# A change to a kernel

A Trainium2 kernel in raw Bass. Each change is traced through the code before it is run; then its result is given, and at the end why.

## The inputs

From the reference program:

~~~python
D_MODEL = 1024
BATCH = 1
SEQ = 256
DEPTH = 2
DEC_BATCH = 1
DEC_SEQ = 1024
PAST_LEN = 512
GRID_W = 64
HEAD_DIM = 64
NA_HEADS = 4
NA_KH = 8
NA_KW = 16
DIFF_HEADS = 4
DIFF_QK_DIM = 32
DIFF_V_DIM = 2 * DIFF_QK_DIM
FNET_GROUPS = 4
FNET_GROUP_DIM = 64
SWA_HEADS = 4
SWA_KV_HEADS = 2
SWA_WINDOW = 128
D_FF = 4 * D_MODEL
Q_BLOCK = 128
ROPE_BASE = 10000.0
NORM_EPS = 1e-6
NEG_INF = -1e30
NA_WIDTH = NA_HEADS * HEAD_DIM
DIFF_QK_WIDTH = DIFF_HEADS * 2 * DIFF_QK_DIM
DIFF_WIDTH = DIFF_HEADS * DIFF_V_DIM
FNET_WIDTH = FNET_GROUPS * FNET_GROUP_DIM
SWA_WIDTH = SWA_HEADS * HEAD_DIM
SWA_KV_WIDTH = SWA_KV_HEADS * HEAD_DIM
MIX_WIDTH = NA_WIDTH + DIFF_WIDTH + FNET_WIDTH + SWA_WIDTH
IN_WIDTH = 3 * NA_WIDTH + 2 * DIFF_QK_WIDTH + DIFF_WIDTH + FNET_WIDTH + SWA_WIDTH + 2 * SWA_KV_WIDTH
kernel_name = 'hybrid_diffusion_prefix_trunk_step'
~~~

The reference program's inputs, by name, type and shape:

~~~text
x_prompt: float32 [1, 256, 1024]
x_sample: float32 [1, 1024, 1024]
cache_na_k: float32 [1, 2, 512, 4, 64]
cache_na_v: float32 [1, 2, 512, 4, 64]
cache_diff_k: float32 [1, 2, 512, 4, 64]
cache_diff_v: float32 [1, 2, 512, 4, 64]
cache_swa_k: float32 [1, 2, 512, 2, 64]
cache_swa_v: float32 [1, 2, 512, 2, 64]
c: float32 [1, 1024]
c_ctx: float32 [1024]
w_ada: float32 [2, 1024, 6144]
b_ada: float32 [2, 6144]
norm1_g: float32 [2, 1024]
norm2_g: float32 [2, 1024]
w_in: float32 [2, 1024, 2304]
na_rpb: float32 [2, 4, 15, 31]
diff_lq1: float32 [2, 32]
diff_lk1: float32 [2, 32]
diff_lq2: float32 [2, 32]
diff_lk2: float32 [2, 32]
diff_subln_g: float32 [2, 64]
w_fourier: float32 [2, 256, 256]
swa_sink: float32 [2, 4]
w_out: float32 [2, 1024, 1024]
w_mlp1: float32 [2, 1024, 4096]
w_mlp2: float32 [2, 4096, 1024]
final_g: float32 [1024]
~~~

## The kernel

This version passes the check below. Parts that the changes do not touch are left out, as marked.

~~~python
import math
from collections import namedtuple
from contextlib import ExitStack
import numpy as np
import concourse.bass as bass
from concourse import mybir
F32 = mybir.dt.float32
F32R = mybir.dt.float32r
ALU = mybir.AluOpType
ACT = mybir.ActivationFunctionType
AX = mybir.AxisListType
P = 128
D = 1024
KT = D // P
SEQ, LAT, PAST, DEPTH = 256, 1024, 512, 2
HALF = LAT // 2
TOK = LAT + SEQ
KEYS = LAT + PAST + SEQ
GRID_W, NA_KH, NA_KW = 64, 8, 16
ROWS = LAT // GRID_W
HD = 64
# ... lines 22 to 26 left out
CHUNKS = [(0, 512), (512, 512), (1024, 256)]
NCH = len(CHUNKS)
UW = 256
FS = float(32) ** -0.5
QS = float(HD) ** -0.5
# ... lines 32 to 38 stand in the diff
NADA, NADA1 = 12, 4
def constants():
    c = {}
    eye = np.eye(P, dtype=np.float32)
    i = np.arange(P)
    c["ident"] = eye
# ... lines 45 to 50 left out
    a = 2.0 * np.pi * (np.outer(np.arange(SEQ), np.arange(SEQ)) % SEQ) / SEQ
    c["dft_ctx"] = np.stack([np.cos(a), np.sin(a)]).astype(np.float32) / np.float32(math.sqrt(SEQ * HD))
    a = 2.0 * np.pi * (np.outer(np.arange(HALF), np.arange(HALF + 1)) % LAT) / LAT
# ... lines 54 to 56 left out
    fold = fold.astype(np.float32) / np.float32(math.sqrt(LAT * HD))
# ... lines 58 to 61 left out
    rope = np.zeros((2, 2, P, LAT), np.float32)
    t = np.arange(LAT)
    for kind, d in enumerate((32, HD)):
# ... lines 65 to 67 left out
        for r in range(P):
# ... lines 69 to 71 left out
            rope[kind, 0, r] = np.cos(a)
            rope[kind, 1, r] = np.sin(a) * (-1.0 if j % n < half else 1.0)
    c["rope"] = rope
# ... lines 75 to 97 left out
def attention_jobs():
    jobs, v = [], 0
    for kind, heads in (("B", [(h, s) for h in range(4) for s in range(2)]), ("A", [(h, 0) for h in range(4)]),
                        ("D", [(h, 0) for h in range(4)])):
        for h, s in heads:
            for c in range(NCH):
                jobs.append((kind, h, s, c, v))
            v += 1
    return jobs
def row_pieces(kind, c):
    out = []
    if c == 2:
        return [(t, 0, LAT + PAST, SEQ, None) for t in range(2)]
    for t in range(4):
        tt = 4 * c + t
        if kind == "B":
            out += [(t, s, 512 * s, 512, None) for s in range(3)]
        elif kind == "A":
            k0, n = (0 if tt < 2 else LAT // 2, 256) if at_edge(tt) else ((tt - 2) * P, 320)
            out += [(t, s, k0 + n * s, n, table_col(tt, k0 // GRID_W, False) + n * s) for s in range(2)]
            out += [(t, 2, LAT, PAST, None)]
        else:
            lo, hi = max(tt - 1, 0), min(tt + 1, LAT // P - 1)
            out += [(t, 0, lo * P, (hi - lo + 1) * P, (lo - tt + 1) * P), (t, 1, LAT, PAST, None)]
    return out
def key_steps(kind, c):
    if c == 2:
        return [(LAT + PAST + P * k, 0, SEQ, None) for k in range(2)]
    out = [(LAT + P * k, 0, 512, None) for k in range(PAST // P)]
    for kt in range(LAT // P):
        if kind == "B":
            out.append((kt * P, 0, 512, None))
            continue
        if kind == "A":
            ts = [t for t in range(4) if (kt // 4 == c if at_edge(4 * c + t) else abs(4 * c + t - kt) <= 2)]
        else:
            ts = [t for t in range(4) if abs(4 * c + t - kt) <= 1]
        if ts:
            q0, n = ts[0] * P, len(ts) * P
            tab = kt if kind == "A" else (4 * c + ts[0] - kt + 1) * P
            out.append((kt * P, q0, n, tab))
    return out
def bias_segments(c, kt, q0, n):
    ts = range(4 * c + q0 // P, 4 * c + (q0 + n) // P)
    runs = [[t for t in ts if at_edge(t) == e] for e in (True, False)]
    return [((r[0] - ts[0]) * P, len(r) * P, table_col(r[0], 2 * kt, True)) for r in runs if r]
# ... lines 144 to 149 left out
PIECES = sum(n_pieces(j) for j in range(NJ))
STEPS = sum(n_steps(j) for j in range(NJ))
PIECE0 = [sum(n_pieces(i) for i in range(j)) for j in range(NJ + 1)]
STEP0 = [sum(n_steps(i) for i in range(j)) for j in range(NJ + 1)]
# ... lines 154 to 178 left out
MAXIMA_AT = [piece_slot(PIECE0[j + 1] - 1) for j in range(NJ)]
ROW_AT = [-1 if MAXIMA_AT[j] < 0 and j == 0 else max(MAXIMA_AT[j] + 1, STEP0[j] - ROW_LEAD) for j in range(NJ)]
assert all(ROW_AT[j] < STEP0[j] for j in range(NJ)) and sorted(ROW_AT) == ROW_AT
TAKE_AT = [STEP0[j + 1] + LAG for j in range(NJ)]
def in_groups():
# ... lines 184 to 209 stand in the diff
GROUPS = in_groups()
# ... lines 211 to 229 stand in the diff
        _x["hi"] = _h
# ... lines 231 to 246 stand in the diff
              for w in range(2)]
STRIPS = [[(8, 49, 0, 1, NA_KW), (0, 8, 0, 0, NA_KW), (57, 7, 48, 0, NA_KW)],
          [(7, 49, 0, 1, NA_KW), (0, 7, 1, 1, 8), (56, 8, 49, 1, 8), (0, 16, 0, 0, 8), (48, 16, 56, 0, 8)]]
def check_strips():
    col = np.arange(GRID_W)
    cstart = np.clip(col - NA_KW // 2, 0, GRID_W - NA_KW)
    cmask = (col[None, :] >= cstart[:, None]) & (col[None, :] < cstart[:, None] + NA_KW)
# ... lines 254 to 263 left out
ADD0 = [sum(1 for a in ADDS if a[0] < j) for j in range(NJ + 1)]
HEAD_DMAS = [7 if JOBS[v * NCH][0] == "B" else 4 for v in range(16)]
HEAD_IN = [16 * sum(HEAD_DMAS[u] for u in range(v + 1) if u % 2 == v % 2) for v in range(16)]
HEAD_ALL = [HEAD_IN[14], HEAD_IN[15]]
REST_DMAS = [(0 if JOBS[v * NCH][0] == "B" else 2) + (3 if JOBS[v * NCH][2] == 0 else 0) for v in range(16)]
REST_IN = [16 * sum(REST_DMAS[u] for u in range(v + 1) if u % 2 == v % 2) for v in range(16)]
REST_ALL = [REST_IN[14], REST_IN[15]]
FIRST_D = [j[0] for j in JOBS].index("D")
PAIRS = [v for v in range(NV) if JOBS[v * NCH][0] != "B" and JOBS[v * NCH][1] % 2 == 1]
# ... lines 273 to 276 left out
D_JOBS = [j for j in range(NJ) if JOBS[j][0] == "D"]
T_USES = [sum(1 for i in range(NT) if i % 2 == b) for b in range(2)]
N_USES = [sum(1 for i in range(NN) if i % 2 == b) for b in range(2)]
R_USES = [sum(1 for i in range(NR) if i % 2 == b) for b in range(2)]
# ... lines 281 to 288 left out
NX = 6 * D // NB
# ... lines 290 to 292 left out
CACHE_AT = [g["i"] for g in GROUPS if g["form"] == "cache"]
U_GROUPS = [[g["i"] for g in GROUPS if g["unit"] == u] for u in range(NU_IN)]
LOAD_AT = [{U_GROUPS[u][0]: u + 2 for u in range(NU_IN - 2)} for _ in range(DEPTH)]
LO_AT = [{U_GROUPS[u][3]: u + 2 for u in range(NU_IN - 2)} for _ in range(DEPTH)]
for _t, _u, _at in ((LOAD_AT, 3, 10), (LOAD_AT, 4, U_GROUPS[2][2]), (LO_AT, 2, 9), (LO_AT, 3, U_GROUPS[2][1]),
                    (LO_AT, 4, U_GROUPS[2][7])):
    for _l in range(DEPTH):
        _t[_l] = {i: u for i, u in _t[_l].items() if u != _u}
        _t[_l][_at] = _u
ADA_AT = {U_GROUPS[0][0] + n - 4: n for n in range(NADA1, NADA)}
Temps = namedtuple("Temps", "sq xr std rstd total")
def trunk(nc, I, O):
    ctx = ExitStack()
    ctx.enter_context(nc.allow_non_contiguous_dma(reason="small vectors are laid over the partitions"))
    def sem(name):
        return ctx.enter_context(nc.semaphore(name))
# ... lines 309 to 319 left out
    def put(name, shape, dt=F32):
        ap, cur["c"] = at(name, shape, dt, cur["c"])
        cur["c"] = -(-cur["c"] // 32) * 32
        return ap
# ... lines 324 to 327 left out
    for s in range(3):
        a, o = at(f"w_hi{s}", [P, 2048], F32R, W0 + s * 16384)
        b, _ = at(f"w_lo{s}", [P, 2048], F32R, o)
        w_hi.append(a)
        w_lo.append(b)
    stage, _ = at("stage", [P, 2048], F32, W0 + 3 * 16384)
    ident = put("ident", [P, P])
# ... lines 335 to 362 left out
    temps = [Temps(sq, xr, std, rstd, [sq_sum]), Temps(sq, xr, std, rstd, fin_sum)]
    t16 = [at(f"border{i}", [P, 512], F32, W0 + 2048 * i)[0] for i in range(8)]
    temps.append(Temps(t16[0:2], t16[2:4], t16[4], t16[5:7], [t16[7], rstd[1]]))
    zf = [put(f"zf{i}", [P, 512]) for i in range(2)]
    z_hi = [put(f"z_hi{i}", [P, 512], F32R) for i in range(2)]
# ... lines 368 to 373 stand in the diff
    rp2 = [put(f"rp2{i}", [P, 512]) for i in range(2)]
    zr = [put("zr0", [P, 512])]
    assert cur["c"] <= TMP2
    tmp()
    nx_w = put("nx_w", [P, KT, NX])
# ... lines 379 to 388 left out
    w_hi.append(a)
    w_lo.append(b)
    ada_w = []
    off = H0
    for s in range(4):
        a, off = at(f"ada_w{s}", [P, KT, 512], F32, off)
        ada_w.append(a)
    m_row, _ = at("m_row", [P, 4, 512], F32, TMP2 + 16384)
    ada_h = [at(f"ada_h{i}", [P, KT // 2, 512], F32, W0 + 32768 + 8192 * i)[0] for i in range(2)]
    x_nat, off = at("x_nat", [P, TOK // P, D], F32, W0)
# ... lines 399 to 402 left out
    dft_x, off = at("dft_x", [P, 2, SEQ // P, SEQ], F32, off)
    g_cs, off = at("g_cs", [P, 2, 2, 256], F32, off)
    fc_e, off = at("fc_e", [P, FKT, 256], F32, off)
    fc_x, off = at("fc_x", [P, SEQ // P, 256], F32, off)
# ... lines 407 to 414 left out
    for s in range(2):
        for lst, nm, shp, dt in ((q1, "q1", [P, TOK], F32R), (q2, "q2", [96, TOK], F32R), (k1, "k1", [P, KEYS], F32R),
                                 (k2, "k2", [96, KEYS], F32R), (vv, "vv", [P, KEYS // P, P], F32)):
            a, off = at(f"{nm}_{s}", shp, dt, off)
            lst.append(a)
    NP_RING = 5
    prob = []
    for s in range(NP_RING):
        a, off = at(f"prob{s}", [P, 512], F32, off)
        prob.append(a)
# ... lines 425 to 429 left out
    for s in range(2):
        for lst, nm in ((na_q, "na_q"), (na_k, "na_k")):
            a, off = at(f"{nm}{s}", [P, TABLE], F32, off)
            lst.append(a)
# ... lines 434 to 437 left out
    for s in range(2):
        a, off = at(f"sb{s}", [P, 512], F32, off)
        sb.append(a)
# ... lines 441 to 461 left out
    y_nat, _ = at("y_nat", [P, TOK // P, D], F32, W0)
    bank = ctx.enter_context(nc.psum_tensor("bank", [P, 8, 512], F32))
    def scratch(name, shape):
        return nc.dram_tensor(name, shape, F32).ap()
    s_q = {k: scratch(f"s_q{k}", [2, 256, TOK]) for k in "ABD"}
    s_k = {k: scratch(f"s_k{k}", [2, 256 if k != "D" else P, KEYS]) for k in "ABD"}
    s_v = scratch("s_v", [TOK, 1024])
    s_o = scratch("s_o", [2, D, TOK])
# ... lines 470 to 487 left out
    n_acc = sem("n_acc")
    n_sq, n_squ, n_std, n_rs, n_t, n_hi, n_lo = (sem("n_sq"), sem("n_squ"), sem("n_std"), sem("n_rs"), sem("n_t"),
                                                 sem("n_hi"), sem("n_lo"))
    z_full = sem("z_full")
    zf_rdy, rp_full, rp_1, rp_2, zr_rdy, zhi_rdy, zlo_rdy = (sem("zf_rdy"), sem("rp_full"), sem("rp_1"), sem("rp_2"),
# ... lines 493 to 498 stand in the diff
    f_in = sem("f_in")
    f_flip, f_fold = sem("f_flip"), sem("f_fold")
    f_gp, f_g, f_full, f_ev, f_o, f_hi, f_lo = (sem("f_gp"), sem("f_g"), sem("f_full"), sem("f_ev"), sem("f_o"), sem("f_hi"),
                                                sem("f_lo"))
# ... lines 503 to 525 left out
    def settle(e):
        e.sem_inc(seen, 1)
    def barrier(e, k):
        settle(e)
        e.drain().then_inc(phase, 1)
        e.wait_ge(phase, 5 * k)
        settle(e)
    SLOT_OUT = [2, 3, 0, 1]
    def unit_slot(n, l=0):
        if n < NU_IN:
            return (n + l) % 3
        if n < NU_IN + NU_OUT:
            return SLOT_OUT[n - NU_IN]
        b, down = divmod(n - NU_IN - NU_OUT, 2)
        return 2 if down else b % 2
    def unit_prev(n):
        if n < NU_IN:
            return max(n - 3, 1) if n >= 3 else None
        if n < NU_IN + NU_OUT + 3:
            return None
        return n - 2 if (n - NU_IN - NU_OUT) % 2 else n - 4
    def hi_unit(pool, l, n, slot, prev):
# ... lines 548 to 550 left out
        settle(pool)
# ... lines 552 to 555 left out
    def load_unit(sp, l, n, src):
        sp.wait_ge(wlo_rdy, l * U_LAYER + n + 1)
        sp.dma_start(stage.rearrange("p (k n) -> p k n", k=src.shape[1]), src).then_inc(stage_full, 16)
# ... lines 559 to 577 left out
        c0, n = CHUNKS[c]
# ... lines 579 to 581 left out
    def square_apart(act, nn, c, x, k):
        c0, n = CHUNKS[c]
# ... lines 584 to 586 left out
        elif acc0(nn, c) + max(x - 2, 0):
# ... lines 588 to 603 left out
    def root(act, nn, c):
# ... lines 605 to 607 left out
        act.activation(temps_of(nn).std[:, :n], bank[:, sum_bank(nn, c), :n], ACT.Sqrt, bias=eps_c, scale=1.0 / D
                       ).then_inc(n_std, 1)
    def upper_norm(act, nn, c, k):
        c0, n = CHUNKS[c]
# ... lines 612 to 630 left out
        c0, n = CHUNKS[c]
# ... lines 632 to 642 left out
        c0, n = CHUNKS[c]
# ... lines 644 to 660 left out
    def _(sp):
        for dst, src in ((ident, I["k_ident"]), (cond[:, :, 0], I["c"].rearrange("b (k p) -> p (b k)", p=P)),
                         (cond[:, :, 1], I["c_ctx"].rearrange("(k p) -> p k", p=P)), (ones, I["k_ones"][:, 0:P]),
                         (pair, I["k_pair"])):
            sp.dma_start(dst, src).then_inc(const_in, 16)
        for t in range(TOK // P):
            src = I["x_sample"][0, t * P:(t + 1) * P] if t < LAT // P else I["x_prompt"][0, t * P - LAT:(t + 1) * P - LAT]
            sp.dma_start(x_nat[:, t], src).then_inc(xin[t // 4], 16)
# ... lines 669 to 683 left out
        for dst, src in ((headsum, I["k_headsum"]), (swap, I["k_swap"].rearrange("s p n -> p s n")),
                         (fin_a[:, :, 0], I["final_g"].rearrange("(k p) -> p k", p=P))):
            sp.dma_start(dst, src).then_inc(late_in, 16)
        sp.dma_start(s_ones, I["k_ones"][0:1, :]).then_inc(ones_in, 16)
        for l in range(DEPTH):
# ... lines 689 to 692 left out
            for i, nm in enumerate(("diff_lq1", "diff_lk1", "diff_lq2", "diff_lk2")):
                sp.dma_start(lam_v[:, i], bass.AP(tensor=I[nm].tensor, offset=l * 32, ap=[[0, P], [1, 32]])
# ... lines 695 to 700 left out
            load_unit(sp, l, 0, w_in_v[l, :, :, 0:UW])
            if l == 0:
                sp.wait_ge(xt_full, FT)
                sp.wait_ge(cond_d, 3)
                load_ada_half(NADA1, 0)
                load_ada_half(NADA1, 1)
# ... lines 707 to 712 stand in the diff
                    what, kind, row = g["dst"]
                    dst = (s_q if what == "q" else s_k)[kind]
                    for part, src in ((0, z_hi[s]), (1, z_lo[s])):
                        sp.dma_start(dst[part, row:row + P, g["col"]:g["col"] + g["n"]],
                                     src[:, :g["n"]].bitcast(F32)).then_inc(z_out[s], 16)
# ... lines 718 to 737 stand in the diff
                    if x or l:
                        sp.wait_ge(z_full, l * NG + (CACHE_AT[x - 1] if x else 0) + 1)
                    b = GROUPS[CACHE_AT[x]]
                    sp.dma_start(cache_n, cache_src[b["kind"]][0, l].rearrange("(t p) h d -> p t (h d)", p=P)[
                        :, :, b["row"]:b["row"] + P]).then_inc(cache_in, 16)
                if g["i"] in LOAD_AT[l]:
                    u = LOAD_AT[l][g["i"]]
                    load_unit(sp, l, u, w_in_v[l, :, :, u * UW:(u + 1) * UW])
                if l == 0 and ADA_AT.get(g["i"], 0) > NADA1:
                    load_ada_half(ADA_AT[g["i"]], 0)
                    load_ada_half(ADA_AT[g["i"]], 1)
                if g["form"] == "rope":
                    r = g["ri"]
                    if r == 0:
                        sp.wait_ge(n_lo, l * (2 * NCH * KT) + (NCH * KT + CREDIT))
                        if l:
                            settle(sp)
                            sp.wait_ge(nx_mods, 4)
                    sp.wait_ge(rp_1, l * NR + r + 1)
                    sp.wait_ge(rp_2, l * NR + r + 1)
                    kd = 0 if g["kind"] == "B" else 1
                    sp.dma_start(rope_t[r % 2], I["k_rope"][kd, :, :, g["c"] * 512:(g["c"] + 1) * 512].rearrange(
                        "s p n -> p s n")).then_inc(rope_in[r % 2], 16)
                if g["i"] >= 1:
                    store(GROUPS[g["i"] - 1])
            store(GROUPS[-1])
            if l == 0:
                sp.wait_ge(ones_in, 16)
            for s in range(2):
# ... lines 767 to 772 stand in the diff
                sp.dma_start(fc_n, fc[0:HALF].rearrange("(t p) n -> p t n", p=P)).then_inc(f_in, 16)
                sp.dma_start(fc_r[:, 0:FKT - 1], fc[HALF + 1:LAT + 1 - P].rearrange("(t p) n -> p t n", p=P)).then_inc(f_in, 16)
                sp.dma_start(fc_r[0:P - 1, FKT - 1], fc[LAT + 1 - P:LAT]).then_inc(f_in, 16)
                sp.dma_start(fc_r[P - 1:P, FKT - 1], fc[0:1]).then_inc(f_in, 16)
                sp.dma_start(flip, I["k_flip"]).then_inc(f_in, 16)
                sp.dma_start(fc_h, fc[HALF:HALF + 1]).then_inc(f_in, 16)
                sp.dma_start(fc_x, fc[LAT:TOK].rearrange("(t p) n -> p t n", p=P)).then_inc(f_in, 16)
# ... lines 780 to 785 left out
            def load_head(v):
# ... lines 787 to 790 left out
                S = head_in[b]
                if kind == "B":
                    r0 = h * 64 + half * 32
                    parts_q = [(0, 0), (32, 1), (64, 0)]
                    parts_k = [(0, 0), (32, 0), (64, 1)]
                    for (row, part), (rk, pk) in zip(parts_q, parts_k):
                        sp.dma_start(q1[b][row:row + 32].bitcast(F32), s_q["B"][part, r0:r0 + 32]).then_inc(S, 16)
                        sp.dma_start(k1[b][rk:rk + 32].bitcast(F32), s_k["B"][pk, r0:r0 + 32]).then_inc(S, 16)
                    sp.dma_start(k1[b][96:97].bitcast(F32), ones_row(KEYS)).then_inc(S, 16)
                else:
                    r0 = h * 64
                    rk = h * 64 if kind == "A" else (h // 2) * 64
                    for part in range(2):
                        sp.dma_start(q1[b][part * 64:part * 64 + 64].bitcast(F32), s_q[kind][part, r0:r0 + 64]
                                     ).then_inc(S, 16)
                        sp.dma_start(k1[b][part * 64:part * 64 + 64].bitcast(F32), s_k[kind][0, rk:rk + 64]
                                     ).then_inc(S, 16)
                    sp.dma_start(q2[b][0:64].bitcast(F32), s_q[kind][0, r0:r0 + 64]).then_inc(rest_in[b], 16)
                    sp.dma_start(k2[b][0:64].bitcast(F32), s_k[kind][1, rk:rk + 64]).then_inc(rest_in[b], 16)
            def load_values(v):
                kind, h, half, _, _ = JOBS[v * NCH]
                S, vb = rest_in[v % 2], h % 2
                if half == 0:
                    if h >= 2 or kind != "B":
                        sp.wait_ge(pv_done, l * STEPS + STEP0[(v - 1) * NCH])
                    c0 = {"A": h * 64, "B": 256 + h * 64, "D": 896 + (h // 2) * 64}[kind]
                    cache = {"A": I["cache_na_v"], "B": I["cache_diff_v"], "D": I["cache_swa_v"]}[kind]
                    hk = h // 2 if kind == "D" else h
                    vs = slice(vb * 64, vb * 64 + 64)
                    sp.dma_start(vv[vb][:, 0:8, vs], s_v[0:LAT, c0:c0 + 64].rearrange("(t p) d -> p t d", p=P)
                                 ).then_inc(S, 16)
                    sp.dma_start(vv[vb][:, 8:12, vs], cache[0, l, :, hk].rearrange("(t p) d -> p t d", p=P)
                                 ).then_inc(S, 16)
                    sp.dma_start(vv[vb][:, 12:14, vs], s_v[LAT:TOK, c0:c0 + 64].rearrange("(t p) d -> p t d", p=P)
                                 ).then_inc(S, 16)
# ... lines 826 to 849 left out
            def store_out(kind, h2, c):
# ... lines 851 to 853 left out
                r0 = {"A": 0, "B": 256, "D": 768}[kind] + h2 * P
                sp.wait_ge(ao_l, l * NAO + i + 1)
                for part, src in ((0, ao_hi[s]), (1, ao_lo[s])):
                    sp.dma_start(s_o[part, r0:r0 + P, c0:c0 + n], src[:, :n].bitcast(F32)).then_inc(ao_out[s], 16)
# ... lines 858 to 863 left out
            for v in range(NV):
# ... lines 865 to 867 left out
                if kind == "A" and 1 <= h < 3:
                    sp.wait_ge(s1_max, l * PIECES + PIECE0[v * NCH])
                    settle(sp)
# ... lines 871 to 878 left out
                if v == 1:
                    sp.wait_ge(toe_in, (l + 1) * TOE_DMAS * 16)
                    sp.wait_ge(b_init, l * 4 + 4)
                    settle(sp)
# ... lines 883 to 888 left out
                if v * NCH == FIRST_D:
                    sp.wait_ge(s1_max, l * PIECES + PIECE0[FIRST_D])
                    settle(sp)
                    sp.wait_ge(s2_add, l * NADD + ADD0[FIRST_D])
                    settle(sp)
                if kind == "D" and h < 2:
# ... lines 895 to 900 left out
            store_out("B", 0, 0)
# ... lines 902 to 942 left out
        for t in range(TOK // P):
            sp.wait_ge(y_ev, y_ev_at(t))
            dst = O["y_sample"][0, t * P:(t + 1) * P] if t < LAT // P else O["y_prompt"][0, t * P - LAT:(t + 1) * P - LAT]
            sp.dma_start(dst, y_nat[:, t]).then_inc(y_out, 16)
# ... lines 947 to 949 left out
    def _(pool):
        pool.sem_inc(mhi_rdy, CREDIT)
        pool.sem_inc(rp_2, CREDIT)
        for l in range(DEPTH):
# ... lines 954 to 957 left out
            def turned(g):
                r = g["ri"]
                pool.wait_ge(zf_rdy, l * NR + r + 1)
                pool.wait_ge(rope_in[r % 2], l * R_USES[r % 2] * 16 + (r // 2 + 1) * 16)
                pool.wait_ge(zr_rdy, l * NR + r + 1)
                pool.tensor_tensor(rp2[r % 2], zf[r % 2], rope_t[r % 2][:, 0], ALU.mult).then_inc(rp_2, 1)
            for g in GROUPS:
                if g["i"] and GROUPS[g["i"] - 1]["form"] == "rope":
                    turned(GROUPS[g["i"] - 1])
                if g.get("first_of_unit") and g["unit"] + 2 < NU_IN:
# ... lines 968 to 970 left out
                    elif u == 2:
# ... lines 972 to 976 left out
            def scale(v):
# ... lines 978 to 981 left out
                if kind != "B":
                    done = sum(1 for p in PAIRS if p < v) * NCH
# ... lines 984 to 986 left out
                    settle(pool)
                    pool.tensor_tensor(o_ad[o], raw, rden[o], ALU.mult).then_inc(o_mul, 1)
                elif half == 0:
                    pool.tensor_tensor(o_b[o, h // 2], raw, rden[o], ALU.mult).then_inc(o_mul, 1)
                else:
                    pool.wait_ge(o_mul, l * NV + v)
                    settle(pool)
# ... lines 994 to 996 left out
            for v in range(NV):
                scale(v)
            pool.wait_ge(sn_o, l * 6 + 6)
            pool.wait_ge(ao_l, (l + 1) * NAO)
            for u in range(NU_OUT):
                if u == 1:
                    for s in range(NCH):
                        pool.wait_ge(ao_out[s], (l + 1) * (NAO // NCH) * 32)
                        settle(pool)
                if u == 2:
                    pool.wait_ge(f_o, (l + 1) * NCH * 2)
                n = NU_IN + u
# ... lines 1009 to 1013 left out
            n = NU_IN + NU_OUT
# ... lines 1015 to 1020 left out
            def hidden(b, bb, c):
                n_ = CHUNKS[c][1]
                for m in range(2):
# ... lines 1024 to 1027 left out
                    settle(pool)
                    pool.tensor_scalar(m_hi[buf][:, m, :n_], m_f[m][:, :n_], 1.0, 0.0, ALU.mult, ALU.add
                                       ).then_inc(mhi_rdy, 1)
            def block_(b, bb, last):
                for c in range(NCH):
                    hidden(b, bb, c)
                    if c == 0 and not last:
                        u = NU_IN + NU_OUT + b * 2 + 2
# ... lines 1036 to 1038 left out
                if not last:
                    u = NU_IN + NU_OUT + b * 2 + 3
# ... lines 1041 to 1060 left out
    def _(act):
# ... lines 1062 to 1065 left out
        act.activation(cond_t[:, 0], cond, ACT.Exp, scale=-1.0).then_inc(cond_e, 1)
        def expand(l, h, r, strip):
            row = BR * GRID_W
            o, n, i, st, w = strip
            src = bass.AP(tensor=(I["na_rpb"] if r == 0 else I["na_rpb_rev"]).tensor,
                          offset=(l * 4 + h) * BR * BC + (i - o) + NA_KW - 1, ap=[[BC, BR], [st - 1, n], [1, w]])
            dst = bass.AP(tensor=s_toe.tensor, offset=((l * 4 + h) * 2 + r) * GRID_W * row + o * row + i,
                          ap=[[GRID_W, BR], [row + st, n], [1, w]])
            act.dma_start(dst, src).then_inc(toe_in, 16)
        def copy_rows(n):
# ... lines 1076 to 1080 left out
            act.activation(m_row[0:98, n % 4], bank[0:98, 2 + n % 2 if n < NADA1 else 7, :], ACT.Copy).then_inc(ada_copied, 1)
# ... lines 1082 to 1092 left out
        for l in range(DEPTH):
            def upper(g, src):
                s = g["hi"] % 2
                if g["hi"] >= 2:
                    act.wait_ge(z_out[s], l * T_USES[s] * 32 + (g["hi"] // 2) * 32)
                act.activation(z_hi[s][:, :g["n"]], src[:, :g["n"]], ACT.Copy, scale=g.get("scale", 1.0)
                               if g["form"] != "rope" else 1.0).then_inc(zhi_rdy, 1)
            def evacuate(g):
                act.wait_ge(z_full, l * NG + g["i"] + 1)
                src = bank[:, g["i"] % 4]
                if g["form"] in ("t", "cache"):
                    upper(g, src)
                elif g["form"] == "rope":
                    r = g["ri"]
# ... lines 1107 to 1117 stand in the diff
                    upper(p, zr[0])
            if l == 0:
                root(act, 0, 2)
                for k in range(KT):
                    upper_norm(act, 0, 0, k)
            for k in range(KT):
                upper_norm(act, l * 2, 1, k)
            for g in GROUPS:
# ... lines 1126 to 1150 left out
            def max_row(j):
                kind, _, _, c, v = JOBS[j]
                c0, n = CHUNKS[c]
                r, dst = (96, q1[v % 2]) if kind == "B" else (64, q2[v % 2])
                act.wait_ge(m_rowp, l * NJ + j + 1)
                act.activation(dst[r:r + 1, c0:c0 + n], bank[r:r + 1, 7, :n], ACT.Copy, scale=-1.0).then_inc(m_rdy, 1)
            def exponentials(j, i):
# ... lines 1158 to 1162 left out
                if tab is None:
                    act.wait_ge(s2_full, l * STEPS + si + 1)
                    src = bank[:, 2 + si % 3, :n]
                else:
                    a = ADD_INDEX[(j, i)]
                    act.wait_ge(s2_add, l * NADD + a + 1)
                    src = sb[a % 2][:, :n]
                act.activation(prob[si % NP_RING][:, :n], src, ACT.Exp, scale=FS if kind == "B" else 1.0
# ... lines 1171 to 1180 left out
            def upper_out(idx, src, n):
# ... lines 1182 to 1184 left out
                act.activation(ao_hi[s][:, :n], src, ACT.Copy).then_inc(ao_h, 1)
# ... lines 1186 to 1189 left out
            def take(j):
# ... lines 1191 to 1195 left out
                act.activation(o_raw[v % 2][:, c0:c0 + n], bank[:, 5 + j % 2, :n], ACT.Copy).then_inc(o_free, 1)
            max_row(0)
            for s in range(STEPS + LAG + 1):
# ... lines 1199 to 1203 left out
                if s < STEPS and i == 0 and JOBS[j][0] == "D":
# ... lines 1205 to 1214 left out
            for x in range(2 * NCH):
                n = CHUNKS[x // 2][1]
                act.wait_ge(sn_full, l * 6 + x + 1)
                act.activation(sn_t[x][:, :n], bank[:, x % 2, :n], ACT.Sqrt, bias=eps_c, scale=1.0 / HD).then_inc(sn_std, 1)
            def transformed(x):
                act.wait_ge(f_full, l * 7 + x + 1)
                act.activation(f_ab[x][:, 0:HALF], bank[:, 2 + x], ACT.Copy).then_inc(f_ev, 1)
# ... lines 1222 to 1225 left out
            def upper_fourier(c):
                c0, n = CHUNKS[c]
                for m in range(2):
                    act.wait_ge(f_o, (l * NCH + c) * 2 + m + 1)
                    act.activation(h_hi[:, 4 + m, c0:c0 + n], bank[:, (0 if c == 1 else 6) + m, :n], ACT.Copy).then_inc(f_hi, 1)
# ... lines 1231 to 1234 left out
            for m in range(2):
                act.wait_ge(f_full, l * 7 + 4 + m + 1)
                act.activation(f_col[:, m:m + 1], bank[:, m, 0:1], ACT.Copy).then_inc(f_ev, 1)
# ... lines 1238 to 1242 left out
            for x in range(4):
                act.wait_ge(f_full, l * 7 + 7)
                act.activation(f_ab[x][:, HALF:HALF + SEQ], bank[:, 2 + x, :SEQ], ACT.Copy).then_inc(f_ev, 1)
# ... lines 1246 to 1276 left out
            def row(i):
# ... lines 1278 to 1280 left out
                act.activation(y_nat[:, 4 * c:4 * c + n // P, k * P:(k + 1) * P],
                               bank[:, i % 4, :n].rearrange("p (t f) -> p t f", f=P), ACT.Copy).then_inc(y_ev, 1)
# ... lines 1283 to 1305 left out
    def _(dve):
# ... lines 1307 to 1321 left out
        dve.tensor_copy(ident_r, ident).then_inc(identr_rdy, 1)
# ... lines 1323 to 1338 left out
        for l in range(DEPTH):
# ... lines 1340 to 1370 left out
            def lower(g, src, scale):
                s = g["hi"] % 2
                n = g["n"]
                dve.wait_ge(zhi_rdy, l * NT + g["hi"] + 1)
                dve.scalar_tensor_tensor(out=z_lo[s][:, :n], in0=src[:, :n], scalar=scale, in1=z_hi[s][:, :n].bitcast(F32),
                                         op0=ALU.mult, op1=ALU.subtract).then_inc(zlo_rdy, 1)
            def evacuate(g):
                if g["form"] in ("t", "cache"):
                    lower(g, bank[:, g["i"] % 4], g.get("scale", 1.0))
                if g["i"] and GROUPS[g["i"] - 1]["form"] == "rope":
                    p = GROUPS[g["i"] - 1]
                    r = p["ri"]
                    dve.wait_ge(rp_full, l * NR + r + 1 + CREDIT)
                    dve.wait_ge(rope_in[r % 2], l * R_USES[r % 2] * 16 + (r // 2 + 1) * 16)
                    dve.tensor_tensor(rp1, bank[:, 4 + r % 2], rope_t[r % 2][:, 1], ALU.mult).then_inc(rp_1, 1)
                    dve.wait_ge(rp_1, l * NR + r + 1 + CREDIT)
                    dve.wait_ge(rp_2, l * NR + r + 1 + CREDIT)
# ... lines 1388 to 1435 left out
            def piece(j, p):
# ... lines 1437 to 1446 left out
                src = bank[:, gi % 2, :n]
                if tab is None:
                    dve.tensor_reduce(mp[j % 2][:, t, x:x + 1], src, AX.X, ALU.max).then_inc(s1_max, 1)
# ... lines 1450 to 1596 left out
            def block_(b, bb, last):
# ... lines 1598 to 1604 left out
                if not last:
                    lo_unit(dve, l, NU_IN + NU_OUT + b * 2 + 2, (bb + 1) % 2)
# ... lines 1607 to 1611 left out
                if not last:
                    lo_unit(dve, l, NU_IN + NU_OUT + b * 2 + 3, 2)
# ... lines 1614 to 1663 left out
    def _(pe):
# ... lines 1665 to 1669 left out
        for i in range(FT):
# ... lines 1671 to 1676 left out
            for t in range(nt):
                mm = pe.transpose(bank[:, 4 + i % 2, t * P:(t + 1) * P], x_nat[:, 4 * c + t, k * P:(k + 1) * P], ident)
# ... lines 1679 to 1688 left out
        def columns(n):
            pe.wait_ge(ada_copied, n + 1)
            for j in range(4):
                x = (n * 4 + j) * 2
                mm = pe.matmul(bank[:, 1 if n < NADA1 else 6, x:x + 2], m_row[0:BIAS_ROW + 1, n % 4, j * P:(j + 1) * P],
                               pair[0:BIAS_ROW + 1], start=True, stop=True)
            mm.then_inc(ada_cols, 1)
        for n in range(NADA1):
# ... lines 1697 to 1702 left out
            if n:
                columns(n - 1)
        columns(NADA1 - 1)
        def ada_late(n):
            if n > NADA1:
                columns(n - 1)
# ... lines 1709 to 1719 left out
        for l in range(DEPTH):
            def in_group(g):
                i = g["i"]
                if i >= 4:
                    p = GROUPS[i - 4]
                    if p["form"] == "rope":
# ... lines 1726 to 1738 stand in the diff
                if g.get("first_of_unit"):
                    pe.wait_ge(wlo_rdy, l * U_LAYER + u + 1 + 1)
                s = unit_slot(u, l)
                for k in range(KT):
                    if g["form"] == "n":
                        t = slice(g["t"] * P, (g["t"] + 1) * P)
                        w = slice(k * UW, (k + 1) * UW)
                        x, mm = three(out, h_hi[:, k, t], h_lo[:, k, t], w_hi[s][:, w], w_lo[s][:, w], k == 0, k == KT - 1)
                    else:
                        w = slice(k * UW + g["m"] * P, k * UW + (g["m"] + 1) * P)
# ... lines 1749 to 1751 left out
                    if k == 0 and g.get("first_of_unit"):
                        x.then_inc(w_used, 1)
                mm.then_inc(z_full, 1)
            def swapped(g):
                r = g["ri"]
                pe.wait_ge(zf_rdy, l * NR + r + 1)
                pe.wait_ge(rp_1, l * NR + r + 1)
                pe.matmul(bank[:, 4 + r % 2], swap[:, 0 if g["kind"] == "B" else 1], zf[r % 2], start=True, stop=True
# ... lines 1760 to 1770 left out
            for g in GROUPS:
                if l == 0 and g["i"] - 2 in ADA_AT:
                    ada_late(ADA_AT[g["i"] - 2])
                if l == 0 and g["i"] == U_GROUPS[2][0]:
                    columns(NADA - 1)
                if g["unit"] == 0 and g["m"] == 0:
# ... lines 1777 to 1784 left out
                if GROUPS[g["i"] - 1]["form"] == "rope":
                    swapped(GROUPS[g["i"] - 1])
# ... lines 1787 to 1789 left out
            def piece(j, p):
# ... lines 1791 to 1798 left out
                rows = 96 if kind == "B" else P
# ... lines 1800 to 1810 left out
            def scores(j, i):
# ... lines 1812 to 1823 left out
                if kind == "B":
# ... lines 1825 to 1829 left out
            def values(j, i):
# ... lines 1831 to 1837 left out
                if i == 0 and kind == "D":
                    d = sum(1 for x in JOBS[:j] if x[0] == "D")
# ... lines 1840 to 1843 left out
                pe.matmul(ob[:, q0:q0 + n], vv[h % 2][:, key0 // P], prob[si % NP_RING][:, :n],
                          start=(i == 0 and kind != "D"), stop=(i == len(steps) - 1)).then_inc(pv_done, 1)
# ... lines 1846 to 1915 left out
            for m2 in range(2):
                mixed(bank[:, 6 + m2, :SEQ], m2, lambda x: f_ab[x][:, HALF:HALF + SEQ], True).then_inc(f_o, 1)
            for q, (c, u, m) in enumerate(OUT_GROUPS):
                c0, n = CHUNKS[c]
                s = unit_slot(NU_IN + u)
                if c == 0 and m == 0:
                    pe.wait_ge(wlo_rdy, l * U_LAYER + NU_IN + u + 1 + 1)
# ... lines 1923 to 1947 left out
            def block_(b, bb):
                def up(c):
                    c0, n = CHUNKS[c]
                    s = bb
                    if c == 0:
                        pe.wait_ge(wlo_rdy, l * U_LAYER + b * 2 + (NU_IN + NU_OUT + 1 + 1))
# ... lines 1954 to 1965 left out
                def down(c):
                    n = CHUNKS[c][1]
                    buf = (bb * 3 + c) % 2
                    if c == 0:
                        pe.wait_ge(wlo_rdy, l * U_LAYER + b * 2 + (NU_IN + NU_OUT + 2 + 1))
# ... lines 1971 to 2009 left out
_OUTS = [("y_prompt", (1, SEQ, D)), ("y_sample", (1, LAT, D)), ("o_na_k", (1, DEPTH, SEQ, 4, HD)),
         ("o_na_v", (1, DEPTH, SEQ, 4, HD)), ("o_df_k", (1, DEPTH, SEQ, 4, HD)), ("o_df_v", (1, DEPTH, SEQ, 4, HD)),
         ("o_sw_k", (1, DEPTH, SEQ, 2, HD)), ("o_sw_v", (1, DEPTH, SEQ, 2, HD))]
def kernel(**inputs):
# ... lines 2014 to 2019 left out
    I = {n: nc.dram_tensor("in_" + n, a.shape, F32, kind="ExternalInput").ap() for n, a in arrays.items()}
    O = {n: nc.dram_tensor("out_" + n, shape, F32, kind="ExternalOutput").ap() for n, shape in _OUTS}
# ... lines 2022 to 2024 left out
~~~

## The check

Each version is built for the chip and then run in the instruction-level simulator with its race detector on. The run must end, and the outputs must be finite and agree with the reference within bounds. A version can fail by a data race, a semaphore race, a deadlock, NaN or inf, wrong values, a read of memory that it has not written, or a refusal by the build. The simulator fills memory that was never written with NaN and refuses most reads of bytes that still belong to an earlier tile.

## Change 1, to the kernel above

~~~diff
--- before.py
+++ after.py
@@ -32,7 +32,7 @@
 NU_IN, NU_OUT, NB = W_IN // UW, D // UW, D_FF // UW
 U_LAYER = NU_IN + NU_OUT + 2 * NB
 IN_UNITS = [("t", "A", "q"), ("t", "A", "k"), ("n", "na_v", 0), ("t", "B", "q"), ("t", "B", "k"), ("n", "df_v", 256),
-            ("n", "fc", 512), ("t", "D", "q"), ("s", "D", "k")]
+            ("n", "fc", 512), ("t", "D", "q"), ("t", "D", "kv")]
 BR, BC = 2 * NA_KH - 1, 2 * NA_KW - 1
 CREDIT = 2
 BIAS_ROW = 100
@@ -184,26 +184,43 @@
     gs = []
     caches = [dict(form="cache", kind=kind, row=rows, unit=-1, col=LAT, n=PAST, dst=("k", kind, rows))
               for kind, rows in (("A", 0), ("A", 128), ("B", 0), ("B", 128), ("D", 0))]
-    def columns(u, c):
+    def column(u, c, m):
         form, kind, what = IN_UNITS[u]
         c0, n = CHUNKS[c]
-        for m in range(2 if form == "t" else 1):
-            rope = kind in "BD" and c < 2
-            col = c0 if what == "q" or c < 2 else LAT + PAST
-            gs.append(dict(form="rope" if rope else "t", unit=u, m=m, c=c, n=n, col=col, kind=kind,
-                           scale=QS if (what == "q" and kind != "B") else 1.0, dst=(what, kind, m * P)))
+        g = dict(unit=u, m=m, c=c, n=n)
+        if what == "kv" and m:
+            gs.append(dict(form="v", turn=0, **g))
+            return
+        keys = what != "q"
+        rope = kind in "BD" and c < 2
+        if keys and c == 2:
+            g["turn"] = m * n
+        gs.append(dict(form="rope" if rope else "t", col=LAT + PAST if keys and c == 2 else c0, kind=kind,
+                       scale=QS if (what == "q" and kind != "B") else 1.0, dst=(what[0], kind, m * P), **g))
+    def turned(u, c):
+        gs.append(dict(form="x", unit=u, c=c, n=512))
     for c in range(NCH):
         for u in range(2):
-            columns(u, c)
+            for m in range(2):
+                column(u, c, m)
     for u, (form, kind, what) in enumerate(IN_UNITS):
-        if form in "ts" and u > 1:
+        if form == "t" and 1 < u < NU_IN - 1:
             for c in range(NCH):
-                columns(u, c)
-        if form in "ns" or (form == "t" and what == "k"):
+                for m in range(2):
+                    column(u, c, m)
+        if u == NU_IN - 1:
+            for c in range(2):
+                column(u, c, 1)
+                column(u, c, 0)
+                turned(u, c)
+            column(u, 2, 0)
+            column(u, 2, 1)
+            gs[-1]["turn"] = SEQ
+        if u == NU_IN - 1 or what == "k":
+            turned(u, 2)
+        if form == "n":
             for t in range(TOK // P):
-                if form == "t" and t < LAT // P:
-                    continue
-                gs.append(dict(form="n", unit=u, t=t, n=UW, nform=form))
+                gs.append(dict(form="n", unit=u, t=t, n=UW))
         if 2 <= u < 2 + len(caches):
             gs.append(caches[u - 2])
     return gs
@@ -211,19 +228,27 @@
 for _u in range(NU_IN):
     [g for g in GROUPS if g["unit"] == _u][-1]["last_of_unit"] = True
     [g for g in GROUPS if g["unit"] == _u][0]["first_of_unit"] = True
-_t = _r = _n = 0
+_t = _r = _n = _v = _x = 0
 for _i, _g in enumerate(GROUPS):
     _g["i"] = _i
+    if "turn" in _g:
+        _g["xi"] = _x
+        _g["vi"] = _v
+        _v += 1
     if _g["form"] == "n":
         _g["ni"] = _n
         _n += 1
-    else:
+    elif _g["form"] == "x":
+        _g["xi"] = _x
+        _g["vi"] = _v - 1
+        _x += 1
+    elif _g["form"] != "v":
         _g["ti"] = _t
         _t += 1
     if _g["form"] == "rope":
         _g["ri"] = _r
         _r += 1
-NG, NT, NR, NN = len(GROUPS), _t, _r, _n
+NG, NT, NR, NN, NTURN, NX_IN = len(GROUPS), _t, _r, _n, _v, _x
 _h = 0
 for _i, _g in enumerate(GROUPS):
     for _x in ([_g] if _g["form"] in ("t", "cache") else []) + ([GROUPS[_i - 1]] if _i and GROUPS[_i - 1]["form"] == "rope" else []):
@@ -231,16 +256,18 @@
         _h += 1
 assert _h == NT and GROUPS[-1]["form"] != "rope"
 def n_stores(g):
-    n = 1 if g["nform"] != "t" else 0
-    if g["t"] >= LAT // P:
-        n += 2 if g["nform"] == "s" else (g["unit"] in (1, 2, 4, 5))
-    return n
+    return 1 + (g["t"] >= LAT // P and g["unit"] in (2, 5))
+def n_turned(g):
+    return (3 if g["c"] == 2 else 1) if g["unit"] == NU_IN - 1 else 1
 _b = [0, 0]
 for _g in GROUPS:
     if _g["form"] == "n":
         _g["stored_before"] = _b[_g["ni"] % 2]
         _b[_g["ni"] % 2] += 16 * n_stores(_g)
 N_BYTES = _b
+X_GROUPS = [_g for _g in GROUPS if _g["form"] == "x"]
+X_OUT = [16 * sum(n_turned(g) for g in X_GROUPS[:x + 1] if g["xi"] % 2 == x % 2) for x in range(NX_IN)]
+X_ALL = [max(X_OUT[x] for x in range(NX_IN) if x % 2 == s) for s in range(2)]
 FKT = HALF // P
 F_DMAS = 14
 BIAS_PARTS = [[(a, 0, 1 - a, FULL_ROWS) for a in range(2)] + [(a, INNER0 + (a + w) * GRID_W, 3 + w, NA_KH) for a in range(2)]
@@ -368,6 +395,8 @@
     z_lo = [put(f"z_lo{i}", [P, 512], F32R) for i in range(2)]
     vn = [put(f"vn{i}", [P, UW]) for i in range(2)]
     cache_n = put("cache_n", [P, 4, P])
+    zv = [put(f"zv{i}", [P, 512]) for i in range(2)]
+    xn = [put(f"xn{i}", [P, 512]) for i in range(2)]
     tmp()
     rope_t = [put(f"rope_t{i}", [P, 2, 512]) for i in range(2)]
     rp1 = put("rp1", [P, 512])
@@ -493,6 +522,7 @@
                                                              sem("zr_rdy"), sem("zhi_rdy"), sem("zlo_rdy"))
     z_out = [sem(f"z_out{i}") for i in range(2)]
     vn_rdy = sem("vn_rdy")
+    zv_rdy, xn_rdy, xn_out = sem("zv_rdy"), sem("xn_rdy"), [sem(f"xn_out{i}") for i in range(2)]
     vn_out = [sem(f"vn_out{i}") for i in range(2)]
     rope_in = [sem(f"rope_in{i}") for i in range(2)]
     cache_in = sem("cache_in")
@@ -707,6 +737,25 @@
             load_unit(sp, l, 1, w_in_v[l, :, :, UW:2 * UW])
             cache_src = {"A": I["cache_na_k"], "B": I["cache_diff_k"], "D": I["cache_swa_k"]}
             def store(g):
+                if g["form"] == "v":
+                    return
+                if g["form"] == "x":
+                    x = g["xi"]
+                    S = xn_out[x % 2]
+                    src = xn[x % 2].rearrange("p (t f) -> p t f", t=4 if g["c"] < 2 else 2)
+                    sp.wait_ge(xn_rdy, l * NX_IN + x + 1)
+                    c0, n = CHUNKS[g["c"]]
+                    if g["unit"] == NU_IN - 1:
+                        sp.dma_start(s_v[c0:c0 + n, 896:1024].rearrange("(t p) f -> p t f", p=P),
+                                     src if g["c"] < 2 else src[:, :, P:UW]).then_inc(S, 16)
+                        if g["c"] == 2:
+                            for nm, f in (("o_sw_k", 0), ("o_sw_v", P)):
+                                sp.dma_start(O[nm][0, l].rearrange("(t p) h d -> p t (h d)", p=P), src[:, :, f:f + P]
+                                             ).then_inc(S, 16)
+                    else:
+                        sp.dma_start(O["o_na_k" if g["unit"] == 1 else "o_df_k"][0, l].rearrange(
+                            "(t p) h d -> p t (h d)", p=P), src).then_inc(S, 16)
+                    return
                 if g["form"] != "n":
                     s = g["hi"] % 2
                     sp.wait_ge(zlo_rdy, l * NT + g["hi"] + 1)
@@ -718,20 +767,12 @@
                     return
                 s = g["ni"] % 2
                 sp.wait_ge(vn_rdy, l * NN + g["ni"] + 1)
-                t, form = g["t"], g["nform"]
-                if form != "t":
-                    c0 = 768 if form == "s" else IN_UNITS[g["unit"]][2]
-                    sp.dma_start(s_v[t * P:(t + 1) * P, c0:c0 + UW], vn[s]).then_inc(vn_out[s], 16)
-                name = {1: "o_na_k", 2: "o_na_v", 4: "o_df_k", 5: "o_df_v"}.get(g["unit"])
-                if t >= LAT // P:
+                t, c0 = g["t"], IN_UNITS[g["unit"]][2]
+                sp.dma_start(s_v[t * P:(t + 1) * P, c0:c0 + UW], vn[s]).then_inc(vn_out[s], 16)
+                name = {2: "o_na_v", 5: "o_df_v"}.get(g["unit"])
+                if t >= LAT // P and name:
                     r0 = t * P - LAT
-                    if name:
-                        sp.dma_start(O[name][0, l, r0:r0 + P].rearrange("t h d -> t (h d)"), vn[s]).then_inc(vn_out[s], 16)
-                    if form == "s":
-                        sp.dma_start(O["o_sw_k"][0, l, r0:r0 + P].rearrange("t h d -> t (h d)"), vn[s][:, 0:P]
-                                     ).then_inc(vn_out[s], 16)
-                        sp.dma_start(O["o_sw_v"][0, l, r0:r0 + P].rearrange("t h d -> t (h d)"), vn[s][:, P:UW]
-                                     ).then_inc(vn_out[s], 16)
+                    sp.dma_start(O[name][0, l, r0:r0 + P].rearrange("t h d -> t (h d)"), vn[s]).then_inc(vn_out[s], 16)
             for g in GROUPS:
                 if g["i"] == U_GROUPS[1][5] or g["i"] - 2 in CACHE_AT[:-1]:
                     x = CACHE_AT.index(g["i"] - 2) + 1 if g["i"] - 2 in CACHE_AT else 0
@@ -767,6 +808,8 @@
                 sp.wait_ge(z_out[s], (l + 1) * T_USES[s] * 32)
                 settle(sp)
                 sp.wait_ge(vn_out[s], (l + 1) * N_BYTES[s])
+                settle(sp)
+                sp.wait_ge(xn_out[s], (l + 1) * X_ALL[s])
             barrier(sp, l * PHASES + 1)
             def load_fourier():
                 fc = s_v[:, 512:768]
@@ -1107,11 +1150,19 @@
                     act.wait_ge(rp_full, l * NR + r + 1)
                     act.wait_ge(rp_2, l * NR + r + 1)
                     act.activation(zf[r % 2], src, ACT.Copy, scale=g["scale"]).then_inc(zf_rdy, 1)
-                else:
+                elif g["form"] == "x":
+                    x = g["xi"]
+                    if x >= 2:
+                        act.wait_ge(xn_out[x % 2], l * X_ALL[x % 2] + X_OUT[x - 2])
+                    act.activation(xn[x % 2], src, ACT.Copy).then_inc(xn_rdy, 1)
+                elif g["form"] == "n":
                     s = g["ni"] % 2
                     if g["ni"] >= 2:
                         act.wait_ge(vn_out[s], l * N_BYTES[s] + g["stored_before"])
                     act.activation(vn[s], src[:, :UW], ACT.Copy).then_inc(vn_rdy, 1)
+                if "turn" in g:
+                    act.activation(zv[g["xi"] % 2][:, g["turn"]:g["turn"] + g["n"]], src[:, :g["n"]], ACT.Copy
+                                   ).then_inc(zv_rdy, 1)
                 if g["i"] and GROUPS[g["i"] - 1]["form"] == "rope":
                     p = GROUPS[g["i"] - 1]
                     act.wait_ge(zr_rdy, l * NR + p["ri"] + 1 + CREDIT)
@@ -1726,13 +1777,26 @@
                         pe.wait_ge(zf_rdy, l * NR + p["ri"] + 1)
                     elif p["form"] == "n":
                         pe.wait_ge(vn_rdy, l * NN + p["ni"] + 1)
-                    else:
+                    elif p["form"] == "x":
+                        pe.wait_ge(xn_rdy, l * NX_IN + p["xi"] + 1)
+                    elif p["form"] != "v":
                         pe.wait_ge(zlo_rdy, l * NT + p["hi"] + 1)
+                    if "turn" in p:
+                        settle(pe)
+                        pe.wait_ge(zv_rdy, l * NTURN + p["vi"] + 1)
                 out = bank[:, i % 4, :g["n"]]
                 if g["form"] == "cache":
                     pe.wait_ge(cache_in, l * 80 + (CACHE_AT.index(i) + 1) * 16)
                     for t in range(4):
                         mm = pe.transpose(out[:, t * P:(t + 1) * P], cache_n[:, t], ident)
+                    mm.then_inc(z_full, 1)
+                    return
+                if g["form"] == "x":
+                    pe.wait_ge(zv_rdy, l * NTURN + g["vi"] + 1)
+                    z = zv[g["xi"] % 2]
+                    for x in range(4):
+                        o = x if g["c"] < 2 else x % 2 * 2 + x // 2
+                        mm = pe.transpose(out[:, o * P:(o + 1) * P], z[:, x * P:(x + 1) * P], ident)
                     mm.then_inc(z_full, 1)
                     return
                 u = g["unit"]
~~~

### Trace

1. The hunks, in order.
   - `IN_UNITS[8]` becomes `("t","D","kv")`.
   - `in_groups` gains forms `v` and `x` and a `turn` column, and drops the `n` groups of units 1, 4 and 8.
   - Numbering adds `xi`, `vi`, `NTURN` and `NX_IN`.
   - `n_stores`, `n_turned`, `X_OUT` and `X_ALL` hold DMA byte counts.
   - New SBUF buffers are `zv[2]` and `xn[2]`, each [128,512] F32. New semaphores are `zv_rdy`, `xn_rdy` and `xn_out[2]`.
   - SP `store` handles `v` and `x`, and its `n` branch shrinks. SP waits for `xn_out` before the barrier.
   - ACT `evacuate` writes `xn` and `zv`.
   - PE `in_group` gets new bank-reuse waits and the `x` transposes into bank `i % 4`.

2. Group order. Groups 0 to 11 keep the order of units 0 and 1, and group 12 is the `x` of unit 1. Unit 4 ends with c=2, m=0,1, then `x`, then its cache group. Unit 8 is v, rope, x (c=0); v, rope, x (c=1); t, v, x (c=2). The last group is `x`, so the assertion against a final rope holds. `U_GROUPS[1][5]` is 11 and `U_GROUPS[2][7]` exists. `ADA_AT` reaches only group 7, so those fixed indices still mean the same groups.

3. Counts. The `x` groups are xi 0 (unit 1), 1 (unit 4) and 2, 3, 4 (unit 8), so `NX_IN` = 5. The turns are 2+2+1+1+2 = 8 = `NTURN`. For unit 1, vi is 0,1 and the `x` carries `_v - 1` = 1. For unit 8, c=0, the `v` has vi 4 and its `x` carries 4. The last pair has vi 6,7 and its `x` carries 7. Each wait asks for exactly the last needed copy. The later `_x` loop reuses the name only after `NX_IN` is taken.

4. Is each `hi` number still matched? A rope gets its number at the following group, here an `x`. ACT and DVE both handle `GROUPS[i-1]` rope outside the form branches, so the split still happens there. A `v` is never followed by a need for `hi`, and `store` returns early for it. The rope count stays 4+4+4+2 = 14.

5. Could ACT overwrite `zv` before PE has transposed it? Slot 0 serves xi 0, 2, 4. Before the `v` of xi 2, ACT has evacuated x0, which began with `act.wait_ge(z_full, l * NG + g["i"] + 1)`. That increment sits on the last of PE's four transposes, and the Trainium skill's TensorE page states that matmuls complete in program order. For xi 4 the intervening x2 does the same, and for slot 1 x1 precedes xi 3. In layer 1 the phase barrier intervenes. That line closes the reuse.

6. Who writes `zv` before its first read? Unit 1, c=2 writes columns 0:256 and 256:512. A c<2 `v` writes 0:512. The last pair writes 0:256 from the `t` and 256:512 from the `v`, whose turn is set to `SEQ`. PE waits for `zv_rdy` at the last `vi`, so all 512 columns exist.

7. `xn` and its DMAs. Per x the DMA counts are 1,1,1,1,3, so `X_OUT` = 16,16,32,32,80 and `X_ALL` = [80,32]. ACT waits for `X_OUT[x-2]`: xi 2 needs 16, xi 3 needs 16, xi 4 needs 32. In layer 1, xi 2 needs 96. Can another DMA fill such a wait? The DMA of xi waits for `xn_rdy`, which follows the same ACT wait, so only earlier transfers can have counted. SP waits for 80 and 32 times (l+1) before the barrier, which protects `s_v` readers and the next layer's first `xn` writes.

8. Bank reuse at i+4. For `p` of form `t` with a turn, PE waits for `zlo_rdy` (DVE's read) and `zv_rdy` (ACT's last read). For `v` it waits for `zv_rdy`, for `x` for `xn_rdy`, and for rope for `zf_rdy`, since rope here has no turn. Every reader is named by a wait.

9. Two engines on one bank: in a `t` group with a turn, ACT does `upper`, which raises `zhi_rdy`, then immediately reads `src` again into `zv`. DVE's `lower` waits only for `zhi_rdy` and reads the same bank. Nothing orders these two reads. They occur at unit 1 c=2, unit 4 c=2 and unit 8 c=2 m=0. The skill's PSUM page counts concurrent ACT and DVE reads of one bank and quadrant as a collision on the chip. Neither read changes a byte, so no value hazard exists; the exposure is whether the detector treats read against read as a bank conflict. This stays open as the main risk.

10. Layout. For c<2, block x goes to o=x, and `xn` viewed as (t f) with t=4 gives token tile t by 128 features. That goes to `s_v[c0:c0+512, 896:1024]`, which `load_values` reads at 896 for D. For c=2, o is 0,2,1,3, which is t*2+m, so t=2, f=256 has K at 0:128 and V at 128:256. `src[:, :, P:UW]`, `o_sw_k` and `o_sw_v` match. Units 1 and 4 store all 256 features, and key scale is 1.0, so the cache outputs are unscaled as before. `s_v` columns 768:896 are no longer written; the printed readers use 0:256, 256:512, 512:768 and 896 up.

11. Operands. PE transposes SBUF F32 into PSUM F32 with `ident`, 512 columns in one 2 KiB bank. ACT reads PSUM and writes SBUF. DMA touches SBUF and DRAM only. All are legal. `w_used` comes from the first group of unit 8, a `v`, which takes the weight path with m=1.

12. Deadlock? At unit 8, PE's `x` needs only ACT's `v` copy. ACT on `x` needs PE's transposes and an old `xn` store. SP storing the rope needs ACT's `x` evacuation, which does not wait for that store. The rope loads wait for the use two ropes back, already past. PE's `swapped` follows the `x`, as it followed other groups. No cycle appears.

13. `n` groups: units 2, 5 and 6 give 30. `n_stores` is 2 for context tiles of units 2 and 5 and 1 otherwise, matching the printed DMAs.

14. Space: the four buffers add 8192 bytes per partition before `tmp()`. The region's limit is in lines left out, so no total can be formed.

15. Weighing: indices, counts, layouts and write-after-read orders close. The riskiest new access is the second ACT read of the bank beside DVE's `lower`. Its reuse by PE is closed by `pe.wait_ge(zv_rdy, l * NTURN + p["vi"] + 1)`, and the overlap itself is read against read. The forecast is a pass, with a bank conflict as the foremost alternative.

Verdict before the run: it passes the check (chance of passing: 66 in 100).

### Result

The version failed with a data race.

~~~text
PsumBankConflict: PSUM bank conflict (core 0): DVE READ(bank) and the earlier Activation READ(bank) both use PSUM bank 2, partitions 0-31, and nothing orders them: the earlier instruction is Activation instruction #82 and engine DVE is only synchronized with Activation instructions through #81.
Prior Instruction I-3761 : ACT Activation out=[dt.float32@zv0_105_set:[[512, 128], [1, 256]]] in=[dt.float32@bank_set+1024:[[4096, 128], [1, 256]], 0, 1, 0] func=ActivationFunctionType.Copy  update:S[zv_rdy]++1
Current Instruction I-8721 : DVE TensorScalarPtr wait:S[zhi_rdy]>=11 out=[dt.float32r@z_lo0_100_set:[[512, 128], [1, 256]]] in=[dt.float32@bank_set+1024:[[4096, 128], [1, 256]], 1, dt.float32@z_hi0_98_set:[[512, 128], [1, 256]]] op0=AluOpType.mult reverse0=False op1=AluOpType.subtract reverse1=False apply_transpose=False is_tensor_scalar_addr=False is_scalar_tensor_tensor=True is_tensor_tensor_scan=False negate_second_output=False  update:S[zlo_rdy]++1
~~~

## Trying a fix

Step 9 of the trace found this fault: Activation #82 is the `zv` copy, and DVE's `lower` holds only `zhi_rdy` >= 11, raised by #81, `upper`. Copying before `upper` orders both bank reads through `zhi_rdy`, at all `t` groups with a turn.

~~~diff
--- before.py
+++ after.py
@@ -1144,4 +1144,7 @@
                 act.wait_ge(z_full, l * NG + g["i"] + 1)
                 src = bank[:, g["i"] % 4]
+                if "turn" in g:
+                    act.activation(zv[g["xi"] % 2][:, g["turn"]:g["turn"] + g["n"]], src[:, :g["n"]], ACT.Copy
+                                   ).then_inc(zv_rdy, 1)
                 if g["form"] in ("t", "cache"):
                     upper(g, src)
@@ -1161,7 +1164,4 @@
                         act.wait_ge(vn_out[s], l * N_BYTES[s] + g["stored_before"])
                     act.activation(vn[s], src[:, :UW], ACT.Copy).then_inc(vn_rdy, 1)
-                if "turn" in g:
-                    act.activation(zv[g["xi"] % 2][:, g["turn"]:g["turn"] + g["n"]], src[:, :g["n"]], ACT.Copy
-                                   ).then_inc(zv_rdy, 1)
                 if g["i"] and GROUPS[g["i"] - 1]["form"] == "rope":
                     p = GROUPS[g["i"] - 1]
~~~

With the `zv` copy ahead of `upper`, the `zhi_rdy` that `lower` awaits is raised by a later Activation instruction, so both reads of the bank are ordered. The copy waits for nothing beyond `z_full`, so no cycle arises, and every count and buffer stays as it was. What remains is a second fault hidden by the first, in the new transposes, the `xn` transfers or lines left out. A pass is likely. Chance of passing: 85 in 100.

The patched version passed the check.

The pass confirms that, with the `zv` copy ahead of `upper`, the `zhi_rdy` that `lower` awaits comes after both ACT reads; the patched version was not run on a chip. The patch cures the fault. It gives up only the unsafe overlap of `lower` with that copy and keeps the whole change. A wait for `zv_rdy` in `lower`, for groups with a turn, would be another place to mend.

## Why change 1 failed

The deciding rule is that two engines must be ordered on one PSUM bank and quadrant, reads against reads included. The PSUM page of the Trainium skill states it. Before the change the printed `t` path had one ACT read, `upper`, and `zhi_rdy` covered it.

A chip could be harmed too, where the two reads overlap in time. The page measured ACT read with DVE read raising `PSUM_COLLISION`, status 1004, with wrong data.

The trace in hindsight. Step 9 found the exact pair, "Nothing orders these two reads", and cited the page. It then said "Neither read changes a byte, so no value hazard exists" and left the matter to what the detector might do. The "no value hazard" is false by the same PSUM page, which says that colliding readers mostly get wrong data.

The printed order of the two ACT reads and of the increment between them settled the failure before the run.

Step 15 carried the error into the verdict. The `zv_rdy` wait it quoted orders only PE's reuse of the bank and says nothing about DVE. Step 8 is true for PE but likewise compares no reader with another reader.

The counts in steps 3, 7 and 13 recount correctly, and the patched version leaves them as they were. Step 1 is wrong to call `n_stores`, `n_turned`, `X_OUT` and `X_ALL` byte counts: the first two count DMAs, and the other two are semaphore counts of 16 per DMA, as step 7 uses them. Step 12 is wrong that PE's `x` needs only ACT's `v` copy, since the bank-reuse wait on `GROUPS[i - 4]` comes before it; neither slip bears on the failure.

To carry over. When a change adds an access to a PSUM bank, check that it is ordered against every other engine's access to the same bank and quadrant, reads against reads included. A semaphore increment that one engine's instruction carries does not cover an access which that engine makes after it.
